# A change to a kernel

A Trainium2 kernel in Tile. Each change is traced through the code before it is run; then its result is given, and at the end why.

## The inputs

From the reference program:

~~~python
D_MODEL = 1024
BATCH = 1
SEQ = 1024
DEPTH = 1
DEC_BATCH = 1
DEC_SEQ = 32
PAST_LEN = 1024
CHUNK = 64
Q_BLOCK = 128
H_A = 8
D_NOPE = 64
D_ROPE = 32
D_VA = 64
D_CQ = 256
D_CKV = 256
ROPE_BASE = 10000.0
H_B = 4
D_HB = 64
W_B = H_B * 2 * D_HB
D_MIX = H_A * D_VA + W_B
D_IN = D_CQ + D_CKV + D_ROPE + 3 * W_B
D_FF = 2816
CONV_W = 3
D_PLE = 256
ALPHA = (2 * DEPTH) ** 0.25
BETA = (8 * DEPTH) ** -0.25
EPS = 1e-5
kernel_name = "hymba_mla_diffattn_convglu_stream_step"
_first_inputs = setup_inputs
_narrow_inputs = setup_inputs
~~~

The reference program's inputs, by name, type and shape:

~~~text
x_prompt: float32 [1, 1024, 1024]
x_sample: float32 [1, 32, 1024]
cache_ckv: float32 [1, 1, 1024, 256]
cache_krope: float32 [1, 1, 1024, 32]
cache_diff_k: float32 [1, 1, 1024, 4, 2, 64]
cache_diff_v: float32 [1, 1, 1024, 4, 128]
state_ffn_conv: float32 [1, 1, 2, 5632]
p_prompt: float32 [1, 1, 1024, 256]
p_sample: float32 [1, 1, 32, 256]
w_in: float32 [1, 1024, 2080]
g_cq: float32 [1, 256]
w_uq: float32 [1, 256, 768]
g_ckv: float32 [1, 256]
w_uk: float32 [1, 256, 512]
w_uv: float32 [1, 256, 512]
lambda_q1: float32 [1, 64]
lambda_k1: float32 [1, 64]
lambda_q2: float32 [1, 64]
lambda_k2: float32 [1, 64]
g_subln: float32 [1, 128]
w_o: float32 [1, 1024, 1024]
ln1_g: float32 [1, 1024]
ln1_b: float32 [1, 1024]
w_up: float32 [1, 1024, 5632]
conv_w: float32 [1, 3, 5632]
conv_b: float32 [1, 5632]
w_down: float32 [1, 2816, 1024]
ln2_g: float32 [1, 1024]
ln2_b: float32 [1, 1024]
w_ple_gate: float32 [1, 1024, 1024]
b_ple_gate: float32 [1, 1024]
w_ple_proj: float32 [1, 256, 1024]
~~~

## The kernel

This version passes the check below. Parts that the changes do not touch are left out, as marked.

~~~python
import math
from contextlib import ExitStack
import concourse.bass as bass
import concourse.tile as tile
from concourse import mybir
from concourse._compat import with_exitstack
F32 = mybir.dt.float32
F32R = mybir.dt.float32r
AF = mybir.ActivationFunctionType
ALU = mybir.AluOpType
AX = mybir.AxisListType
D = 1024
SEQ = 1024
DEC = 32
H_A = 8
H_B = 4
D_FF = 2816
NF = D_FF // 128
ALPHA = 2.0 ** 0.25
EPS = 1e-5
LAM_INIT = 0.8 - 0.6 * math.exp(-0.3 * 0)
SCALE_A = 96.0 ** -0.5
SCALE_B = 64.0 ** -0.5
BIG = 3.0e38
T = 1058
S0 = 1026
NB = ((0, 354), (354, 352), (706, 352))
TOK = [(t * 128, 128) for t in range(8)] + [(S0, DEC)]
@with_exitstack
def layer(ctx: ExitStack, tc: tile.TileContext, a, o):
    nc = tc.nc
    PE, ACT, DVE, POOL, SP = nc.tensor, nc.scalar, nc.vector, nc.gpsimd, nc.sync
    cpool = ctx.enter_context(tc.tile_pool(name="cpool", bufs=1))
    G = ctx.enter_context(tc.tile_pool(name="G", bufs=8))
    WP = ctx.enter_context(tc.tile_pool(name="WP", bufs=6))
    SL = ctx.enter_context(tc.tile_pool(name="SL", bufs=4))
    ST = ctx.enter_context(tc.tile_pool(name="ST", bufs=2))
    SM = ctx.enter_context(tc.tile_pool(name="SM", bufs=4))
    PM = ctx.enter_context(tc.tile_pool(name="PM", bufs=4, space=bass.MemoryType.PSUM))
    PD = ctx.enter_context(tc.tile_pool(name="PD", bufs=2, space=bass.MemoryType.PSUM))
    uid = [0]
    def nm(s):
        uid[0] += 1
        return f"{s}{uid[0]}"
    def gtile(shape, dt=F32R):
        return G.tile(shape, dt, tag="g", name=nm("g"))
    def pair(shape=(128, 2, T), dt=F32R):
        return WP.tile(list(shape), dt, tag="w", name=nm("w"))
    def slab(shape=(128, T), dt=F32):
        return SL.tile(list(shape), dt, tag="s", name=nm("s"))
    def stg(shape=(128, T)):
        return ST.tile(list(shape), F32, tag="t", name=nm("t"))
    def pm(shape=(128, 512)):
        return PM.tile(list(shape), F32, tag="m", name=nm("pm"))
    def pd(shape=(128, 1024)):
        return PD.tile(list(shape), F32, tag="d", name=nm("pd"))
    def small(n, dt=F32, tag=None, bufs=None):
        return SM.tile([128, n], dt, tag=tag or f"sm{n}", name=nm("sm"), bufs=bufs)
    def f(ap):
        return ap.bitcast(F32)
    def sub(eng, out, x, y):
        eng.tensor_tensor(out, x, y, ALU.subtract)
    def split(hi, lo, src, eng=None):
        ACT.copy(hi, src)
        sub(eng or DVE, lo, src, f(hi))
    gate = [None]
    def held(ins):
        if gate[0] is not None:
            tc.add_manual_dep(
                ins.ins,
                gate[0].ins.name,
                mybir.DependencyInfo(mybir.DependencyClass.NoSync, mybir.DependencyReason.DATA),
                reason="not ahead of its phase",
            )
        return ins
    def load(dst, src):
        return held(SP.dma_start(dst, src))
    def zero(ap):
        return held(POOL.memset(ap, 0.0))
    def scale(eng, out, x, s):
        return eng.tensor_scalar(out, x, s, 0.0, ALU.mult, ALU.add)
    def wload(srcs, n, eng=None):
        st = stg()
        for off, width, src in srcs:
            v = st[:, off : off + width]
            if len(src.shape) == 3:
                v = v.rearrange("p (a b) -> p a b", a=src.shape[1])
            load(v, src)
        w = pair()
        split(w[:, 0, :n], w[:, 1, :n], st[:, :n], eng)
        return w
    def three(ps, pairs):
        last = len(pairs) - 1
        for i, (sh, sl, mh, ml) in enumerate(pairs):
            PE.matmul(ps, sh, mh, start=(i == 0), stop=False)
            PE.matmul(ps, sh, ml, start=False, stop=False)
            PE.matmul(ps, sl, mh, start=False, stop=(i == last))
    def sample_rows(ps, st, wk, K, N):
        for k in range(K):
            hi, lo = wk(k)
            PE.matmul(ps[: 2 * DEC, :N], st(k), hi, start=(k == 0), stop=False)
            PE.matmul(ps[: 2 * DEC, :N], st(k), lo, start=False, stop=(k == K - 1))
    def compact(tiles, nk):
        d = small(512, F32R, tag="sam", bufs=1)[:, : nk * 64].rearrange("p (k h c) -> p k h c", k=nk, h=2)
        for i, g in enumerate(tiles):
            kk = min(2, nk - 2 * i)
            ACT.copy(d[:, 2 * i : 2 * i + kk], f(g[:, :kk, :, S0:T]))
        return d.rearrange("p k h c -> p k (h c)")
    def srow():
        return small(512, tag="srow", bufs=2)
    ident = cpool.tile([128, 128], F32, name="ident")
    SP.dma_start(ident, a["c_id"])
    neghalf = cpool.tile([128, 1], F32, name="neghalf")
    POOL.memset(neghalf, -0.5)
    def rstd(out, var, n, scale):
        v = small(n)
        w = v[: out.shape[0], :n]
        DVE.tensor_scalar(w, var, scale, EPS, ALU.mult, ALU.add)
        POOL.tensor_tensor(out, w, neghalf[: out.shape[0], 0:1].to_broadcast([out.shape[0], n]), ALU.pow)
    w_in = a["w_in"].rearrange("(k p) c -> p k c", p=128)
    xT = [gtile([128, 2, 2, T]) for _ in range(4)]
    for g in xT:
        POOL.memset(f(g[:, :, :, 1024:S0]), 0.0)
    def x_in(t):
        c0, n = TOK[t]
        st = stg()
        load(st[:n, :D], a["x_p"][c0 : c0 + n, :] if t < 8 else a["x_s"][:, :])
        for q in range(2):
            ps = pm((128, 4, 128))
            for j in range(4):
                k = 4 * q + j
                PE.transpose(ps[:, j, :n], st[:n, k * 128 : (k + 1) * 128], ident[:n, :n])
            for i in range(2):
                d = xT[2 * q + i]
                split(d[:, :, 0, c0 : c0 + n], d[:, :, 1, c0 : c0 + n], ps[:, 2 * i : 2 * i + 2, :n])
    def xs(k, hl, c0, n):
        return xT[k // 2][:, k % 2, hl, c0 : c0 + n]
    def feat_w(c):
        return wload([(0, 1024, w_in[:, :, c : c + 128])], 1024)
    def feat_block(w, dst, b):
        wv = w[:, :, :1024].rearrange("p h (k c) -> p h k c", k=8)
        c0, n = NB[b]
        ps = pm()
        three(ps[:, :n], [(wv[:, 0, k], wv[:, 1, k], xs(k, 0, c0, n), xs(k, 1, c0, n)) for k in range(8)])
        ACT.copy(dst[:, c0 : c0 + n], ps[:, :n])
    dk = gtile([128, 4, T], F32)
    dq = gtile([128, 4, T], F32)
    for t in (0, 1, 2):
        x_in(t)
# ... lines 150 to 174 left out
    def tok_tile(t, wk, N, out):
        c0, n = TOK[t]
        ps = pm()
        if t < 8:
            three(ps[:, :N], [(xs(k, 0, c0, n), xs(k, 1, c0, n), *wk(k)) for k in range(8)])
            out(ps[:, :N])
        else:
            sample_rows(ps, lambda k: xsam[:, k], wk, 8, N)
            s = srow()
            ACT.copy(s[:DEC, :N], ps[DEC : 2 * DEC, :N])
            DVE.tensor_tensor(s[:DEC, :N], ps[:DEC, :N], s[:DEC, :N], ALU.add)
            out(s[:DEC, :N])
    rows_s = cpool.tile([DEC, 1024], F32, name="rows_s", tag="x4")
# ... lines 188 to 199 left out
        def out_c(ps):
            n = ps.shape[0]
            junk = srow()
            ss = small(2)
            ACT.activation(junk[:n, :256], ps[:, :256], AF.Square, accum_out=ss[:n, 0:1])
            rstd(ss[:n, 1:2], ss[:n, 0:1], 1, 1.0 / 256.0)
            d = (cc[:, t] if t < 8 else cc_s)[:, which * 256 : (which + 1) * 256]
            DVE.scalar_tensor_tensor(d, ps[:, :256], ss[:n, 1:2], gbc[:n, which], ALU.mult, ALU.mult)
            if which:
                ACT.copy(kraw[:n, t], ps[:, 256:288])
                SP.dma_start(o["ckv_p"][t * 128 : (t + 1) * 128, :] if t < 8 else o["ckv_s"], d)
# ... lines 211 to 216 left out
    kr = cpool.tile([128, 9, 32], F32, name="kr")
# ... lines 218 to 229 left out
    lam = cpool.tile([128, 1], F32, name="lam")
# ... lines 231 to 234 left out
    ls = cpool.tile([128, 4], F32, name="ls")
# ... lines 236 to 241 left out
    g8 = cpool.tile([128, 128], F32, name="g8")
    load(g8, a["g_subln"].to_broadcast([128, 128]))
    scale(POOL, g8, g8, 1.0 - LAM_INIT)
    def dk_rows(t):
        c0, n = TOK[t]
        ps = pm((128, 4, 128))
        for h in range(4):
            PE.transpose(ps[:n, h], dk[:, h, c0 : c0 + n], ident)
        s = srow()
        ACT.copy(s[:n], ps[:n].rearrange("p h c -> p (h c)"))
        SP.dma_start(o["dk_p"][c0 : c0 + n, :] if t < 8 else o["dk_s"], s[:n])
    mixB = dq
    col = cpool.tile([128, 4], F32, name="col")
    load(col, a["c_col"])
    coef = cpool.tile([128, 1], F32, name="coef")
    DVE.tensor_scalar(coef, lam, col[:, 3:4], col[:, 2:3], ALU.mult, ALU.add)
    V = {}
    def sb_init():
        V["ds"] = slab()
        load(V["ds"][:, :1056], a["c_ds"])
        V["qbd"] = qbd = slab((128, 4, 2, 128), F32R)
        POOL.memset(f(qbd), 0.0)
        for h in range(4):
            for m in range(2):
                r = m * 64
                c = (h % 2) * 64 + m * 32
                split(qbd[r : r + 64, h, 0, c : c + 32], qbd[r : r + 64, h, 1, c : c + 32], dq[r : r + 64, h, S0:T])
        V["ptc"] = slab((128, 8, 128))
        V["ptl"] = cpool.tile([DEC, 128], F32, name="ptl", tag="ptl")
    def sb_keys(g, q):
        if q == 0:
            V["dkT"] = [pair() for _ in range(2)]
            for i in range(2):
                split(V["dkT"][i][:, 0, 1024:1056], V["dkT"][i][:, 1, 1024:1056], dk[:, 2 * g + i, S0:T])
        st = stg()
        load(st[:, :1024].rearrange("p (k c) -> p k c", k=4),
             a["cache_dk"].rearrange("(k p) c -> p k c", p=128)[:, 4 * q : 4 * q + 4, g * 256 : (g + 1) * 256])
        for i in range(2):
            ps = pm()
            for j in range(4):
                PE.transpose(ps[:, j * 128 : (j + 1) * 128], st[:, j * 256 + i * 128 : j * 256 + (i + 1) * 128], ident)
            cs = slice(512 * q, 512 * q + 512)
            split(V["dkT"][i][:, 0, cs], V["dkT"][i][:, 1, cs], ps)
    def sb_scores(g):
        sb = slab()
        st = small(8, tag="bst", bufs=4)
        qbd, dkT = V["qbd"], V["dkT"]
        for b in range(3):
            c = slice(352 * b, 352 * b + 352)
            ps = pm()
            three(ps[:, :352], [(qbd[:, 2 * g + i, 0], qbd[:, 2 * g + i, 1], dkT[i][:, 0, c], dkT[i][:, 1, c]) for i in range(2)])
            DVE.scalar_tensor_tensor(sb[:, c], V["ds"][:, c], col[:, g : g + 1], ps[:, :352], ALU.mult, ALU.add)
        DVE.reduce_max(st[:, 0:1], sb[:, :1056], AX.X)
        DVE.tensor_scalar(st[:, 1:2], st[:, 0:1], -SCALE_B, None, ALU.mult)
        ACT.activation(sb[:, :1056], sb[:, :1056], AF.Exp, bias=st[:, 1:2], scale=SCALE_B, accum_out=st[:, 2:3])
        DVE.reciprocal(st[:, 3:4], st[:, 2:3])
        DVE.tensor_tensor(st[:, 4:5], st[:, 3:4], coef, ALU.mult)
        scale(POOL, sb[:, :1056], sb[:, :1056], st[:, 4:5])
        V["sb"] = sb
    def sb_turn(g):
        sb = V["sb"]
        for k in range(9):
            n = 128 if k < 8 else DEC
            pt = pm()
            PE.transpose(pt[:n, :128], sb[:, k * 128 : k * 128 + n], ident)
            v = pt[:n, :128].rearrange("p (h m q) -> p h m q", h=2, m=2)
            d = V["ptc"][:, k, g * 64 : (g + 1) * 64] if k < 8 else V["ptl"][:, g * 64 : (g + 1) * 64]
            d = d.rearrange("p (h q) -> p h q", h=2)
            ACT.copy(d, v[:, :, 0])
            DVE.tensor_tensor(d, v[:, :, 1], d, ALU.add)
    def sb_values(k0):
        if k0 == 0:
            V["po"] = pd()
        st = stg()
        load(st[:, :1024].rearrange("p (k c) -> p k c", k=2),
             a["cache_dv"].rearrange("(k p) c -> p k c", p=128)[:, k0 : k0 + 2])
        for j in range(2):
            PE.matmul(V["po"][:, :512], V["ptc"][:, k0 + j], st[:, j * 512 : (j + 1) * 512], start=(k0 + j == 0), stop=False)
    def sb_end():
        po = V["po"]
        PE.matmul(po[:, :512], V["ptl"], dv_s, start=False, stop=True)
        ob = srow()[:, :128]
        for h in range(4):
            ACT.copy(ob[h * 32 : (h + 1) * 32], po[h * 32 : (h + 1) * 32, h * 128 : (h + 1) * 128])
        junk = srow()[:, :128]
        ss = small(2)
        ACT.activation(junk, ob, AF.Square, accum_out=ss[:, 0:1])
        rstd(ss[:, 1:2], ss[:, 0:1], 1, 1.0 / 128.0)
        DVE.scalar_tensor_tensor(ob, ob, ss[:, 1:2], g8, ALU.mult, ALU.mult)
        pt = pm()
        PE.transpose(pt[:, :128], ob, ident)
        ACT.copy(mixB[:, :, S0:T], pt[:, :128].rearrange("p (h q) -> p h q", h=4))
    steps = [sb_init]
    for g in range(2):
        steps += [lambda g=g: sb_keys(g, 0), lambda g=g: sb_keys(g, 1), lambda g=g: sb_scores(g)]
        steps += [lambda t=t: dk_rows(t) for t in (range(0, 4) if g == 0 else range(4, 9))]
        steps += [lambda g=g: sb_turn(g)]
    steps += [lambda k=k: sb_values(k) for k in range(0, 8, 2)]
    dv = gtile([128, 8, 512], F32)
    for blk in range(2):
        wd = [wload([(0, 1024, w_in[:, 4 * i : 4 * i + 4, 1568 + 256 * blk : 1824 + 256 * blk])], 1024) for i in range(2)]
        for t in (8, 0, 1, 2, 3, 4, 5, 6, 7):
            def out_dv(ps, t=t):
                d = dv[:, t] if t < 8 else dv_s
                ACT.copy(d[:, 256 * blk : 256 * blk + 256], ps)
                if blk:
                    SP.dma_start(o["dv_p"][t * 128 : (t + 1) * 128, :] if t < 8 else o["dv_s"], d)
            tok_tile(t, lambda k: tuple(wd[k // 4][:, hl, (k % 4) * 256 : (k % 4 + 1) * 256] for hl in (0, 1)), 256, out_dv)
            if steps:
                steps.pop(0)()
            if blk and steps:
                steps.pop(0)()
    for s in steps:
        s()
    sb_end()
    def softmax_rows(ps, bias, n, sc, out, mx):
        DVE.tensor_tensor_reduce(out, ps, bias, -sc, BIG, ALU.add, ALU.min, mx)
    def chunks(n):
        r = [(c, min(512, n - c)) for c in range(0, n, 512)]
        return [(c, max(w, 256)) for c, w in r]
    hooks = {}
    def hook(n, *fs):
        hooks.setdefault(n, []).extend(fs)
    bm, kq = {}, {}
    def prep_b(h):
        def bias():
            bm[h] = slab()
            if h == 0:
                load(bm[0][:, :1024], a["c_dist"])
            scale(POOL, bm[h][:, :1024], bm[max(h - 1, 0)][:, :1024], 0.25 if h else -2.0)
        def keys(m):
            r, q = m * 64, 64 - m * 64
            t4 = gtile([128, 4, T])
            K, Qh, Ql = t4[:, 0], t4[:, 1], t4[:, 2]
            ACT.copy(K[r : r + 64, :1024], dk[r : r + 64, h, :1024])
            scale(POOL, Qh[r : r + 64, :1024], dq[r : r + 64, h, :1024], 1.0)
            kq[h, m] = (K, Qh, Ql, t4)
        def low(m, c):
            r, q = m * 64, 64 - m * 64
            K, Qh, Ql, t4 = kq[h, m]
            cs = slice(c, c + 512)
            sub(DVE if h == 0 else POOL, Ql[r : r + 64, cs], dq[r : r + 64, h, cs], f(Qh[r : r + 64, cs]))
            sub(DVE if h == 0 else POOL, K[q : q + 64, cs], dk[r : r + 64, h, cs], f(K[r : r + 64, cs]))
            if c:
                SP.dma_start(f(t4[q : q + 64, 1:3, :1024]), f(t4[r : r + 64, 1:3, :1024]))
        return [lambda: (bias(), keys(0)), lambda: low(0, 0), lambda: low(0, 512), lambda: keys(1), lambda: low(1, 0), lambda: low(1, 512)]
    class UnitB:
        group = {}
        def __init__(self, h, i):
            self.h, self.i = h, i
        def front(self):
            h, i = self.h, self.i
            n = 128 * (i + 1)
            if i % 4 == 3:
                UnitB.group[h, i // 4] = small(16, tag="bss", bufs=3)
            ss = UnitB.group[h, i // 4]
            self.p = p2 = pair((128, 2, T), F32)
            st = small(8, tag="bst", bufs=4)
            for m in range(2):
                K, Qh, Ql, _ = kq[h, m]
                ps = pd()
                for c, w in chunks(n):
                    PE.matmul(ps[:, c : c + w], Qh[:, i * 128 : (i + 1) * 128], K[:, c : c + w], start=True, stop=False)
                    PE.matmul(ps[:, c : c + w], Ql[:, i * 128 : (i + 1) * 128], K[:, c : c + w], start=False, stop=True)
                softmax_rows(ps[:, :n], bm[h][:, 896 - 128 * i : 1024], n, SCALE_B, p2[:, m, :n], st[:, m : m + 1])
                acc = ss[:, i % 4 : i % 4 + 1] if m == 0 else st[:, 2:3]
                ACT.activation(p2[:, m, :n], p2[:, m, :n], AF.Exp, bias=st[:, m : m + 1], scale=-1.0, accum_out=acc)
            DVE.reciprocal(st[:, 3:4], st[:, 2:3])
            DVE.tensor_scalar(st[:, 4:5], ss[:, i % 4 : i % 4 + 1], st[:, 3:4], lam[:, 0:1], ALU.mult, ALU.mult)
            DVE.scalar_tensor_tensor(p2[:, 0, :n], p2[:, 1, :n], st[:, 4:5], p2[:, 0, :n], ALU.mult, ALU.add)
        def back(self):
            h, i, p2 = self.h, self.i, self.p
            ss = UnitB.group[h, i // 4]
            if i % 4 == 3:
                UnitB.po = pm((128, 4, 128))
            po = UnitB.po
            pT = slab((128, 8, 128))
            for k0 in range(0, i + 1, 4):
                kn = min(4, i + 1 - k0)
                pt = pm((128, 4, 128))
                for j in range(kn):
                    PE.transpose(pt[:, j], p2[:, 0, (k0 + j) * 128 : (k0 + j + 1) * 128], ident)
                ACT.copy(pT[:, k0 : k0 + kn], pt[:, :kn])
            ii = i % 4
            for k in range(i + 1):
                PE.matmul(po[:, ii], pT[:, k], dv[:, k, h * 128 : (h + 1) * 128], start=(k == 0), stop=(k == i))
            junk = srow()[:, :128]
            ACT.activation(junk, po[:, ii], AF.Square, accum_out=ss[:, 4 + ii : 5 + ii])
            if ii:
                return
            DVE.scalar_tensor_tensor(ss[:, 8:12], ss[:, 0:4], EPS, ss[:, 0:4], ALU.mult, ALU.mult)
            DVE.scalar_tensor_tensor(ss[:, 8:12], ss[:, 4:8], 1.0 / 128.0, ss[:, 8:12], ALU.mult, ALU.add)
            POOL.tensor_tensor(ss[:, 12:16], ss[:, 8:12], neghalf[:, 0:1].to_broadcast([128, 4]), ALU.pow)
            ob = small(512, tag="sam", bufs=1)
            for q in range(4):
                DVE.scalar_tensor_tensor(ob[:, q * 128 : (q + 1) * 128], po[:, q], ss[:, 12 + q : 13 + q], g8, ALU.mult, ALU.mult)
            hook(UnitB.step + 3, lambda: self.finish(ob))
        def finish(self, ob):
            h, half = self.h, self.i // 4
            pt = pm((128, 4, 128))
            for q in range(4):
                PE.transpose(pt[:, q], ob[:, q * 128 : (q + 1) * 128], ident)
            UnitB.last = ACT.copy(mixB[:, h, half * 512 : (half + 1) * 512], pt.rearrange("p a b -> p (a b)"))
    w_uq = a["w_uq"].rearrange("(k p) (h c) -> p k h c", p=128, c=96)
    w_uk = a["w_uk"].rearrange("(k p) c -> p k c", p=128)
    w_uv = a["w_uv"].rearrange("(k p) c -> p k c", p=128)
    SWAP = [(i + 16) % 32 for i in range(32)]
    L = {"vt": {}, "qrp": {}}
    def latent_in(t):
        if t == 0:
            L["cq"], L["ck"] = gtile([128, 2, 2, T]), gtile([128, 2, 2, T])
        c0, n = TOK[t]
        src = cc[:, t] if t < 8 else cc_s
        ps = pm((128, 4, 128))
        for j in range(4):
            PE.transpose(ps[:, j, :n], src[:, j * 128 : (j + 1) * 128], ident[:n, :n])
        for i, d in enumerate((L["cq"], L["ck"])):
            split(d[:, :, 0, c0 : c0 + n], d[:, :, 1, c0 : c0 + n], ps[:, 2 * i : 2 * i + 2, :n])
        if t == 8:
            for d in (L["cq"], L["ck"]):
                ACT.copy(d[:, :, :, 1024:S0], f(d[:, :, :, S0 : S0 + 2]))
    def weights_a(hf):
        h0 = 4 * hf
        L["wq"] = wload(
            [(256 * k, 256, w_uq[:, k, h0 : h0 + 4, 0:64]) for k in range(2)]
            + [(512 + 128 * k, 128, w_uq[:, k, h0 : h0 + 4, 64:96]) for k in range(2)],
            768,
        )
        L["wkv"] = wload(
            [(0, 512, w_uk[:, :, h0 * 64 : h0 * 64 + 256]), (512, 512, w_uv[:, :, h0 * 64 : h0 * 64 + 256])],
            1024,
        )
    def values(hf, t):
        if t == 0:
            L["vt"][hf] = gtile([128, 8, 4, 128])
        vt, wkv, ck = L["vt"][hf], L["wkv"], L["ck"]
        ps = pm()
        three(ps[:, :256], [(ck[:, k, 0, t * 128 : (t + 1) * 128], ck[:, k, 1, t * 128 : (t + 1) * 128],
                             wkv[:, 0, 512 + 256 * k : 768 + 256 * k], wkv[:, 1, 512 + 256 * k : 768 + 256 * k]) for k in range(2)])
        v = ps[:, :256].rearrange("p (h two c) -> p h two c", h=2, two=2)
        d = vt[:, t].rearrange("p (h two) c -> p h two c", two=2)
        for e in range(2):
            split(d[:, :, e, 64 * e : 64 * e + 64], d[:, :, e, 64 - 64 * e : 128 - 64 * e], v[:, :, e])
    def keys_init():
        L["QK"] = QK = [gtile([128, 2, 2, T]) for _ in range(2)]
        L["krs"] = krs = cpool.tile([128, DEC], F32R, name="krs")
        kps = pd()
        for t in range(8):
            PE.transpose(kps[:32, t * 128 : (t + 1) * 128], kr[:, t], ident)
        for e in range(2):
            split(QK[e][64:96, 1, 0, :1024], QK[e][64:96, 1, 1, :1024], kps[:32, :1024])
        kps = pm()
        PE.transpose(kps[:32, :DEC], kr[:DEC, 8], ident[:DEC, :DEC])
        ACT.copy(krs[0:32], kps[:32, :DEC])
        ACT.copy(krs[32:64], kps[:32, :DEC])
        sub(DVE, krs[64:96], kps[:32, :DEC], f(krs[0:32]))
        L["mixA"] = gtile([128, 4, T], F32)
        L["mask"] = slab()
        load(L["mask"][:, :1024], a["c_mask"])
        L["qsn"] = cpool.tile([128, 4, 64], F32, name="qs_nope", tag="y1")
        POOL.memset(L["qsn"], 0.0)
        L["qsr"] = cpool.tile([128, 2, 128], F32R, name="qs_rope", tag="y2")
    def rotary(hf):
        wq, cq = L["wq"], L["cq"]
        qrp = L["qrp"][hf] = pair()
        for c0, n in NB:
            tab = stg()
            load(tab[:, : 2 * n].rearrange("p (a c) -> p a c", a=2), a["c_rq"].rearrange("a p c -> p a c")[:, :, c0 : c0 + n])
            ps = pm()
            three(ps[:, :n], [(wq[:, 0, 512 + 128 * k : 640 + 128 * k], wq[:, 1, 512 + 128 * k : 640 + 128 * k],
                               cq[:, k, 0, c0 : c0 + n], cq[:, k, 1, c0 : c0 + n]) for k in range(2)])
            x, y = srow()[:, :n], srow()[:, :n]
            ACT.copy(y, ps[:, :n])
            DVE.tensor_tensor(x, ps[:, :n], tab[:, :n], ALU.mult)
            DVE.stream_shuffle(y, y, SWAP)
            POOL.tensor_tensor(y, y, tab[:, n : 2 * n], ALU.mult)
            DVE.tensor_tensor(x, x, y, ALU.add)
            split(qrp[:, 0, c0 : c0 + n], qrp[:, 1, c0 : c0 + n], x)
        for j in range(4):
            r = slice(32 * j, 32 * j + 32)
            for part, rows in ((0, 0), (1, 32), (0, 64)):
                ACT.copy(L["qsr"][rows : rows + 32, hf, 32 * j : 32 * j + 32], f(qrp[r, part, S0:T]))
    KB = ((0, 512), (512, 512))
    def prep_a(pr, park):
        hf, pp = pr // 2, pr % 2
        QK, qrp = L["QK"], L["qrp"][hf]
        if park:
            L["park"] = slab()
        j = 2 * pp
        SP.dma_start(f(QK[0][64:96, 0]), f(qrp[32 * j : 32 * j + 32]))
        if not park:
            SP.dma_start(f(QK[1][64:96, 0]), f(qrp[32 * j + 32 : 32 * j + 64]))
        for which in range(2):
            cT = L["ck"] if which else L["cq"]
            ww = L["wkv"] if which else L["wq"]
            for c0, n in KB if which else NB:
                ps = pm()
                three(ps[:, :n], [(ww[:, 0, 256 * k + 128 * pp : 256 * k + 128 * pp + 128],
                                   ww[:, 1, 256 * k + 128 * pp : 256 * k + 128 * pp + 128],
                                   cT[:, k, 0, c0 : c0 + n], cT[:, k, 1, c0 : c0 + n]) for k in range(2)])
                cs = slice(c0, c0 + n)
                split(QK[0][0:64, which, 0, cs], QK[0][0:64, which, 1, cs], ps[0:64, :n])
                if park:
                    ACT.copy(L["park"][64 * which : 64 * which + 64, cs], ps[64:128, :n])
                else:
                    split(QK[1][0:64, which, 0, cs], QK[1][0:64, which, 1, cs], ps[64:128, :n])
                if c0 + n == T:
                    for e in range(2):
                        r = slice(64 * e, 64 * e + 64)
                        ACT.copy(L["qsn"][r, pr, 32 * e : 32 * e + 32], ps[r, S0 - c0 : T - c0])
    def unpark(pr):
        hf, j = pr // 2, 2 * (pr % 2) + 1
        d, src = L["QK"][1], L["park"]
        SP.dma_start(f(d[64:96, 0]), f(L["qrp"][hf][32 * j : 32 * j + 32]))
        for which in range(2):
            s = src[64 * which : 64 * which + 64, :1024]
            h, l = d[0:64, which, 0, :1024], d[0:64, which, 1, :1024]
            scale(POOL, h, s, 1.0)
            if which:
                DVE.tensor_tensor(l, s, f(h), ALU.subtract)
            else:
                sub(POOL, l, s, f(h))
    class UnitA:
        pts = {}
        def __init__(self, h, i):
            self.h, self.i = h, i
        def front(self):
            h, i = self.h, self.i
            n = 128 * (i + 1)
            qk = L["QK"][h % 2]
            Q, K = qk[:96, 0], qk[:96, 1]
            self.p = p = slab() if i % 3 else stg()
            st = small(4, tag="ast", bufs=4)
            ps = pd()
            for c, w in chunks(n):
                three(ps[:, c : c + w], [(Q[:, 0, i * 128 : (i + 1) * 128], Q[:, 1, i * 128 : (i + 1) * 128],
                                          K[:, 0, c : c + w], K[:, 1, c : c + w])])
            softmax_rows(ps[:, :n], L["mask"][:, 896 - 128 * i : 1024], n, SCALE_A, p[:, :n], st[:, 0:1])
            ACT.activation(p[:, :n], p[:, :n], AF.Exp, bias=st[:, 0:1], scale=-1.0, accum_out=st[:, 1:2])
            DVE.reciprocal(st[:, 2:3], st[:, 1:2])
            UnitA.last = scale(POOL, p[:, :n], p[:, :n], st[:, 2:3])
        def back(self):
            h, i, p = self.h, self.i, self.p
            vt = L["vt"][h // 4]
            j, ib = divmod(i, 2)
            kt = 2 * (j + 1)
            if ib:
                UnitA.pts = [pair((128, 2, 4, 256)) for _ in range((kt + 3) // 4)]
            pts = UnitA.pts
            if i in (7, 3):
                UnitA.po = pm()
            po = UnitA.po
            for k0 in range(0, i + 1, 4):
                kn = min(4, i + 1 - k0)
                pt = pm((128, 4, 128))
                for jj in range(kn):
                    PE.transpose(pt[:, jj], p[:, (k0 + jj) * 128 : (k0 + jj + 1) * 128], ident)
                d = pts[k0 // 4]
                split(d[:, 0, :kn, 128 * ib : 128 * ib + 128], d[:, 1, :kn, 128 * ib : 128 * ib + 128], pt[:, :kn])
            if ib:
                POOL.memset(f(pts[-1][:, :, (kt - 1) % 4, 0:128]), 0.0)
                return
            c = 256 * (j % 2)
            for k in range(kt):
                for hl in range(2):
                    PE.matmul(po[:, c : c + 256], vt[:, k, h % 4], pts[k // 4][:, hl, k % 4],
                              start=(k == 0 and hl == 0), stop=(k == kt - 1 and hl == 1))
            if j % 2 == 0:
                e = h % 2
                own, oth = slice(64 * e, 64 * e + 64), slice(64 - 64 * e, 128 - 64 * e)
                d = L["mixA"][own, h // 2, 256 * j : 256 * j + 512]
                ACT.copy(d, po[oth])
                DVE.tensor_tensor(d, po[own], d, ALU.add)
    def sa_query():
        x = pair((128, 2, T), F32)
        L["wukT"] = wukT = x[:, 0, :1024].rearrange("p (a b) -> p a b", a=4)
        st = stg()
        load(st[:, :1024].rearrange("p (k c) -> p k c", k=2), w_uk)
        for k in range(2):
            ps = pm((128, 4, 128))
            for pr in range(4):
                PE.transpose(ps[:, pr], st[:, k * 512 + pr * 128 : k * 512 + pr * 128 + 128], ident)
            ACT.copy(wukT[:, :, k * 128 : (k + 1) * 128], ps)
        L["qab"] = qab = pair((128, 2, 2, 256))
        for k in range(2):
            ps = pm()
# ... lines 628 to 630 left out
    def sa_load():
        L["cth"] = gtile([128, 2, 2, T])
        g = gtile([128, 2, 2, T], F32)
        L["call"] = g[:, 0].rearrange("p a b -> p (a b)")[:, :2048].rearrange("p (k c) -> p k c", k=8)
        L["pta"] = g[:, 1].rearrange("p a b -> p (a b)")[:, :2048].rearrange("p (k c) -> p k c", k=8)
        load(L["call"], a["cache_ckv"].rearrange("(k p) c -> p k c", p=128))
    def sa_keys(k):
        cth, call = L["cth"], L["call"]
        for q in range(2):
            ps = pm()
            for j in range(4):
                PE.transpose(ps[:, j * 128 : (j + 1) * 128], call[:, 4 * q + j, k * 128 : (k + 1) * 128], ident)
            split(cth[:, k, 0, 512 * q : 512 * q + 512], cth[:, k, 1, 512 * q : 512 * q + 512], ps)
        ACT.copy(cth[:, k, :, 1024:1056], f(L["ck"][:, k, :, S0:T]))
    def sa_rotary():
        crs = stg()[:, :256].rearrange("p (k c) -> p k c", k=8)
        load(crs, a["cache_kr"].rearrange("(k p) c -> p k c", p=128))
        krc = L["krc"] = pair()[:, 0]
        kps = pd()
        for t in range(8):
            PE.transpose(kps[:32, t * 128 : (t + 1) * 128], crs[:, t], ident)
        ACT.copy(krc[0:32, :1024], kps[:32])
        ACT.copy(krc[32:64, :1024], kps[:32])
        sub(DVE, krc[64:96, :1024], kps[:32], f(krc[0:32, :1024]))
        ACT.copy(krc[:96, 1024:1056], f(L["krs"][:96]))
        L["ptal"] = cpool.tile([DEC, 256], F32, name="ptal", tag="ptl")
    def sa_scores(g):
        sb = L["sb", g] = slab()
        st = small(8, tag="bst", bufs=4)
        gs = slice(128 * g, 128 * g + 128)
        qab, cth, krc = L["qab"], L["cth"], L["krc"]
        for b in range(3):
            c = slice(352 * b, 352 * b + 352)
            ps = pm()
            PE.matmul(ps[:, :352], L["qsr"][:96, g], krc[:96, c], start=True, stop=False)
            for k in range(2):
                PE.matmul(ps[:, :352], qab[:, k, 0, gs], cth[:, k, 0, c], start=False, stop=False)
                PE.matmul(ps[:, :352], qab[:, k, 0, gs], cth[:, k, 1, c], start=False, stop=False)
                PE.matmul(ps[:, :352], qab[:, k, 1, gs], cth[:, k, 0, c], start=False, stop=(k == 1))
            ACT.copy(sb[:, c], ps[:, :352])
        DVE.reduce_max(st[:, 0:1], sb[:, :1056], AX.X)
        DVE.tensor_scalar(st[:, 1:2], st[:, 0:1], -SCALE_A, None, ALU.mult)
        ACT.activation(sb[:, :1056], sb[:, :1056], AF.Exp, bias=st[:, 1:2], scale=SCALE_A, accum_out=st[:, 2:3])
        DVE.reciprocal(st[:, 3:4], st[:, 2:3])
        scale(POOL, sb[:, :1056], sb[:, :1056], st[:, 3:4])
    def sa_turn(g):
        sb = L["sb", g]
        gs = slice(128 * g, 128 * g + 128)
        for k0 in range(0, 8, 4):
            pt = pm((128, 4, 128))
            for j in range(4):
                PE.transpose(pt[:, j], sb[:, (k0 + j) * 128 : (k0 + j + 1) * 128], ident)
            ACT.copy(L["pta"][:, k0 : k0 + 4, gs], pt)
        pt = pm()
        PE.transpose(pt[:DEC, :128], sb[:, 1024:1056], ident)
        ACT.copy(L["ptal"][:, gs], pt[:DEC, :128])
    def sa_values(k):
        if k == 0:
            L["ola"] = srow()
        ps = pm()
        for j in range(8):
            PE.matmul(ps[:, :256], L["call"][:, j, k * 128 : (k + 1) * 128], L["pta"][:, j], start=(j == 0), stop=False)
        PE.matmul(ps[:, :256], cc_s[:, 256 + k * 128 : 384 + k * 128], L["ptal"], start=False, stop=True)
        ACT.copy(L["ola"][:, k * 256 : (k + 1) * 256], ps[:, :256])
    def sa_end():
        wv = stg()
        load(wv[:, :1024].rearrange("p (k c) -> p k c", k=2), w_uv)
        ola = L["ola"]
        ps = pm()
        for pr in range(4):
            for k in range(2):
                PE.matmul(ps[:, pr * 64 : pr * 64 + 64], wv[:, k * 512 + pr * 128 : k * 512 + pr * 128 + 128],
                          ola[:, k * 256 + pr * 64 : k * 256 + pr * 64 + 64], start=(k == 0), stop=(k == 1))
        v = ps[:, :256].rearrange("p (pr e q) -> p pr e q", pr=4, e=2)
        for e in range(2):
            ACT.copy(L["mixA"][64 * e : 64 * e + 64, :, S0:T], v[64 * e : 64 * e + 64, :, e])
    units = [UnitB(h, i) for h in range(4) for i in range(7, -1, -1)]
    units += [UnitA(h, i) for h in range(8) for i in range(7, -1, -1)]
    def open_gate():
        gate[0] = UnitB.last
    for h in range(3):
        for k, st in enumerate(prep_b(h + 1)):
            hook(8 * h + 1 + k, st)
    for t in range(9):
        hook(24 + t // 2, lambda t=t: latent_in(t))
    hook(24, open_gate, lambda: weights_a(0))
    hook(27, keys_init)
    hook(28, lambda: rotary(0))
    hook(30, lambda: prep_a(0, False))
    for t in range(8):
        hook(31, lambda t=t: values(0, t))
    for pr in range(1, 4):
        base = 32 + 16 * pr
        if pr == 2:
            hook(base - 14, lambda: weights_a(1))
            for t in range(8):
                hook(base - 12 + t // 2, lambda t=t: values(1, t))
            hook(base - 8, lambda: rotary(1))
        hook(base - 5, lambda pr=pr: prep_a(pr, True))
        hook(base + 3, lambda pr=pr: unpark(pr))
    for n, s in enumerate((sa_load, sa_query, lambda: sa_keys(0), lambda: sa_keys(1), sa_rotary, lambda: sa_scores(0),
                           lambda: sa_scores(1), lambda: sa_turn(0), lambda: sa_turn(1), lambda: sa_values(0), lambda: sa_values(1), sa_end)):
        hook(84 + n, s)
    for st in prep_b(0):
        st()
    LAG = 3
    for n in range(len(units) + LAG):
        UnitB.step = n
        for s in hooks.get(n, ()):
            s()
        if n < len(units):
            units[n].front()
        if n >= LAG:
            units[n - LAG].back()
    mixA = L["mixA"]
    gate[0] = UnitA.last
    acc = [gtile([128, 4, 1024], F32) for _ in range(2)]
    acc_s = cpool.tile([DEC, 1024], F32, name="acc_s", tag="x4")
    def arow(t):
        return acc[t // 4][:, t % 4] if t < 8 else acc_s
    hT = [gtile([128, 2, 2, T]) for _ in range(4)]
    order = (8, 7, 6, 5, 4, 3, 2, 1, 0)
    def mix_in(t):
        c0, n = TOK[t]
        for i in range(4):
            src = (mixA if i < 2 else mixB)[:, 2 * (i % 2) : 2 * (i % 2) + 2, c0 : c0 + n]
            split(hT[i][:, :, 0, c0 : c0 + n], hT[i][:, :, 1, c0 : c0 + n], src)
    mix_in(8)
    msam = compact(hT, 8)
    w_o = a["w_o"].rearrange("(k p) c -> p k c", p=128)
    lng = slab()
    lnb = slab()
    load(lng[:, :D], a["ln1_g"].to_broadcast([128, D]))
    load(lnb[:, :D], a["ln1_b"].to_broadcast([128, D]))
    def hs(k, hl, c0, n):
        return hT[k // 2][:, k % 2, hl, c0 : c0 + n]
    def proj_rows(t, wk, N, K=8, st=hs):
        c0, n = TOK[t]
        ps = pm()
        if t < 8:
            three(ps[:, :N], [(st(k, 0, c0, n), st(k, 1, c0, n), *wk(k)) for k in range(K)])
            return ps[:, :N], None
        sample_rows(ps, lambda k: msam[:, k], wk, K, N)
        return ps[:DEC, :N], ps[DEC : 2 * DEC, :N]
    def wo_block(c, N):
        return [wload([(0, 1024, w_o[:, i * (1024 // N) : (i + 1) * (1024 // N), c : c + N])], 1024) for i in range(8 * N // 1024)]
    def wo_at(ws, N):
        per = 1024 // N
        return lambda k: tuple(ws[k // per][:, hl, (k % per) * N : (k % per + 1) * N] for hl in (0, 1))
    def residual(t, c, N, ps, ps2, x):
        n = TOK[t][1]
        d = arow(t)[:n, c : c + N]
        DVE.scalar_tensor_tensor(d, x, ALPHA, ps, ALU.mult, ALU.add)
        if ps2 is not None:
            lo = small(512, tag="srow", bufs=2)
            ACT.copy(lo[:n, :N], ps2)
            DVE.tensor_tensor(d, d, lo[:n, :N], ALU.add)
    def xload(t, c, N):
        n = TOK[t][1]
        st = stg()
        load(st[:n, :N], a["x_p"][t * 128 : (t + 1) * 128, c : c + N] if t < 8 else a["x_s"][:, c : c + N])
        return st[:n, :N]
    def norm(r, n, g, b):
        bs = small(12, tag="bn")
        mv = small(4, tag="mv")
        for i in range(2):
            DVE.bn_stats(bs[:n, 6 * i : 6 * i + 6], r[:, 512 * i : 512 * i + 512])
        DVE.bn_aggr(mv[:n, 0:2], bs[:n].rearrange("p (a b) -> p a b", a=2))
        rstd(mv[:n, 2:3], mv[:n, 1:2], 1, 1.0)
        DVE.tensor_scalar(r, r, mv[:n, 0:1], mv[:n, 2:3], ALU.subtract, ALU.mult)
        POOL.tensor_tensor(r, r, g[:n, :D], ALU.mult)
        POOL.tensor_tensor(r, r, b[:n, :D], ALU.add)
# ... lines 803 to 812 left out
    def h_rows(t):
        x = xload(t, 512, 512)
        for i in (2, 3):
            ps, ps2 = proj_rows(t, wo_at(wb[i], 256), 256)
            residual(t, 256 * i, 256, ps, ps2, x[:, 256 * (i - 2) : 256 * (i - 1)])
        norm(arow(t)[: TOK[t][1]], TOK[t][1], lng, lnb)
    def h_cols(t):
        c0, n = TOK[t]
        r = arow(t)[:n]
        ps = pd((128, 8, 128))
        for j in range(8):
            PE.transpose(ps[:, j, :n], r[:, j * 128 : (j + 1) * 128], ident[:n, :n])
        for i in range(4):
            d = hT[i]
            split(d[:, :, 0, c0 : c0 + n], d[:, :, 1, c0 : c0 + n], ps[:, 2 * i : 2 * i + 2, :n])
        scale(POOL, r, r, ALPHA)
    NM = 2 * NF
    cp = cpool.tile([128, 6, NM], F32, name="cp", tag="y1")
# ... lines 831 to 838 left out
    ucol = cpool.tile([128, 4, NM], F32, name="ucol", tag="y2")
    w_up = a["w_up"].rearrange("(k p) c -> p k c", p=128)
    w_dn = a["w_down"].rearrange("(k p) c -> p k c", p=128)
    def up_w(m):
        return wload([(0, 1024, w_up[:, :, m * 128 : (m + 1) * 128])], 1024)
    def up_block(w, U, b):
        wv_ = w[:, :, :1024].rearrange("p h (k c) -> p h k c", k=8)
        c0, n = NB[b]
        ps = pm()
        three(ps[:, :n], [(wv_[:, 0, k], wv_[:, 1, k], hs(k, 0, c0, n), hs(k, 1, c0, n)) for k in range(8)])
        ACT.copy(U[:, 2 + c0 : 2 + c0 + n], ps[:, :n])
    def up_slab():
        U = slab((128, T + 2))
        held(POOL.memset(U[:, 0:2], 0.0))
        return U
    def conv(m, U):
        ACT.copy(U[:, S0 : S0 + 2], cp[:, 4:6, m])
        POOL.tensor_copy(ucol[:, 0:2, m], U[:, 1024:1026])
        POOL.tensor_copy(ucol[:, 2:4, m], U[:, T : T + 2])
        z = slab()
        DVE.tensor_scalar(z, U[:, 0:T], cp[:, 0, m : m + 1], cp[:, 3, m : m + 1], ALU.mult, ALU.add)
        for j in (1, 2):
            DVE.scalar_tensor_tensor(z, U[:, j : j + T], cp[:, j, m : m + 1], z, ALU.mult, ALU.add)
        return z
    def up(m):
        w = up_w(m)
        U = up_slab()
        for b in (2, 1, 0):
            up_block(w, U, b)
        return conv(m, U)
    groups = [list(range(i, min(i + 4, NF))) for i in range(0, NF, 4)]
    acts = {}
    UnitF = [None]
    def glu(fi, zg=None):
        zg = up(fi) if zg is None else zg
        ACT.activation(zg, zg, AF.Gelu)
        zv = up(NF + fi)
        UnitF[0] = DVE.tensor_tensor(zg, zg, zv, ALU.mult)
        return zg
    def keep(fi, zg):
        if fi % 2 == 0:
            acts[fi // 2] = gtile([128, 2, 2, T])
        d = acts[fi // 2][:, fi % 2]
        split(d[:, 0], d[:, 1], zg)
# ... lines 883 to 885 left out
        at = lambda i: acts[fs[i] // 2][:, fs[i] % 2]
# ... lines 887 to 897 left out
    def wdown(fs):
        return [wload([(0, 1024, w_dn[:, fi])], 1024) for fi in fs]
    NLAG = 2
# ... lines 901 to 917 left out
    def down(fs, ws):
        asam = compact([acts[fi // 2] for fi in fs[::2]], len(fs))
        for t in order:
            for c in (0, 512):
                down_rows(t, fs, ws, c, asam)
# ... lines 923 to 936 left out
        st = stg()
# ... lines 938 to 959 left out
    def p_in(t):
        c0, n = TOK[t]
        st = stg()
        load(st[:n, :256], a["p_p"][t * 128 : (t + 1) * 128, :] if t < 8 else a["p_s"])
        ps = pm((128, 4, 128))
        for k in range(2):
            PE.transpose(ps[:, k, :n], st[:n, k * 128 : (k + 1) * 128], ident[:n, :n])
        for k in range(2):
            split(pT[k][:, 0, c0 : c0 + n], pT[k][:, 1, c0 : c0 + n], ps[:, k, :n])
    h2 = {}
    def y_norm(t):
        for c in (0, 512):
            down_rows(t, fs, ws, c, asam)
        norm(arow(t)[: TOK[t][1]], TOK[t][1], tabs[:, 0], tabs[:, 1])
    def y_cols(t):
        n = TOK[t][1]
        r = arow(t)[:n]
        h2[t] = [slab((128, 8, 128), F32R) for _ in range(2)]
        ps = pd((128, 8, 128))
        for j in range(8):
            PE.transpose(ps[:, j, :n], r[:, j * 128 : (j + 1) * 128], ident[:n, :n])
        split(h2[t][0][:, :, :n], h2[t][1][:, :, :n], ps[:, :, :n])
# ... lines 982 to 1005 left out
_NAMES = {
# ... lines 1007 to 1019 left out
_OUTS = [
# ... lines 1021 to 1061 left out
def kernel(**inputs):
# ... lines 1063 to 1071 left out
    for k, v in data.items():
        arrays[f"in_{k}"] = v
        a[k] = nc.dram_tensor(f"in_{k}", v.shape, _mybir.dt.from_np(v.dtype), kind="ExternalInput").ap()
    for k, s, _ in _OUTS:
        o[k] = nc.dram_tensor(f"out_{k}", s, F32, kind="ExternalOutput").ap()
# ... lines 1077 to 1081 left out
~~~

## The check

Each version is built for the chip and then run in the instruction-level simulator with its race detector on. The run must end, and the outputs must be finite and agree with the reference within bounds. A version can fail by a data race, a semaphore race, a deadlock, NaN or inf, wrong values, a read of memory that it has not written, or a refusal by the build. The simulator fills memory that was never written with NaN and refuses most reads of bytes that still belong to an earlier tile. Tile gives a tile its slot at its first write; tiles of one tag take their slots in the order in which the code first writes them, while other ready work may be reordered; a deadlock over slots is found when the kernel is built.

## Change 1, to the kernel above

~~~diff
--- before.py
+++ after.py
@@ -79,16 +79,20 @@
         return held(POOL.memset(ap, 0.0))
     def scale(eng, out, x, s):
         return eng.tensor_scalar(out, x, s, 0.0, ALU.mult, ALU.add)
-    def wload(srcs, n, eng=None):
+    def stage(srcs):
         st = stg()
         for off, width, src in srcs:
             v = st[:, off : off + width]
             if len(src.shape) == 3:
                 v = v.rearrange("p (a b) -> p a b", a=src.shape[1])
             load(v, src)
+        return st
+    def parts(st, n, eng=None):
         w = pair()
         split(w[:, 0, :n], w[:, 1, :n], st[:, :n], eng)
         return w
+    def wload(srcs, n, eng=None):
+        return parts(stage(srcs), n, eng)
     def three(ps, pairs):
         last = len(pairs) - 1
         for i, (sh, sl, mh, ml) in enumerate(pairs):
@@ -317,7 +321,7 @@
              a["cache_dv"].rearrange("(k p) c -> p k c", p=128)[:, k0 : k0 + 2])
         for j in range(2):
             PE.matmul(V["po"][:, :512], V["ptc"][:, k0 + j], st[:, j * 512 : (j + 1) * 512], start=(k0 + j == 0), stop=False)
-    def sb_end():
+    def sb_sum():
         po = V["po"]
         PE.matmul(po[:, :512], V["ptl"], dv_s, start=False, stop=True)
         ob = srow()[:, :128]
@@ -328,15 +332,47 @@
         ACT.activation(junk, ob, AF.Square, accum_out=ss[:, 0:1])
         rstd(ss[:, 1:2], ss[:, 0:1], 1, 1.0 / 128.0)
         DVE.scalar_tensor_tensor(ob, ob, ss[:, 1:2], g8, ALU.mult, ALU.mult)
+        V["ob"] = ob
+    def sb_end():
         pt = pm()
-        PE.transpose(pt[:, :128], ob, ident)
+        PE.transpose(pt[:, :128], V["ob"], ident)
         ACT.copy(mixB[:, :, S0:T], pt[:, :128].rearrange("p (h q) -> p h q", h=4))
+    bm, kq = {}, {}
+    def prep_b(h):
+        def bias():
+            bm[h] = slab()
+            if h == 0:
+                load(bm[0][:, :1024], a["c_dist"])
+            scale(POOL, bm[h][:, :1024], bm[max(h - 1, 0)][:, :1024], 0.25 if h else -2.0)
+        def keys(m):
+            r, q = m * 64, 64 - m * 64
+            if h:
+                t4 = gtile([128, 4, T])
+                K, Q = t4[:, 0], t4[:, 1:3]
+            else:
+                if m == 0:
+                    V["k0"] = pair()
+                K, Q = V["k0"][:, m], pair()
+            Qh, Ql = Q[:, 0], Q[:, 1]
+            ACT.copy(K[r : r + 64, :1024], dk[r : r + 64, h, :1024])
+            scale(POOL, Qh[r : r + 64, :1024], dq[r : r + 64, h, :1024], 1.0)
+            kq[h, m] = (K, Qh, Ql, Q)
+        def low(m, c):
+            r, q = m * 64, 64 - m * 64
+            K, Qh, Ql, Q = kq[h, m]
+            cs = slice(c, c + 512)
+            sub(DVE if h == 0 else POOL, Ql[r : r + 64, cs], dq[r : r + 64, h, cs], f(Qh[r : r + 64, cs]))
+            sub(DVE if h == 0 else POOL, K[q : q + 64, cs], dk[r : r + 64, h, cs], f(K[r : r + 64, cs]))
+            if c:
+                SP.dma_start(f(Q[q : q + 64, :, :1024]), f(Q[r : r + 64, :, :1024]))
+        return [lambda: (bias(), keys(0)), lambda: low(0, 0), lambda: low(0, 512), lambda: keys(1), lambda: low(1, 0), lambda: low(1, 512)]
     steps = [sb_init]
     for g in range(2):
         steps += [lambda g=g: sb_keys(g, 0), lambda g=g: sb_keys(g, 1), lambda g=g: sb_scores(g)]
         steps += [lambda t=t: dk_rows(t) for t in (range(0, 4) if g == 0 else range(4, 9))]
         steps += [lambda g=g: sb_turn(g)]
     steps += [lambda k=k: sb_values(k) for k in range(0, 8, 2)]
+    steps += prep_b(0)
     dv = gtile([128, 8, 512], F32)
     for blk in range(2):
         wd = [wload([(0, 1024, w_in[:, 4 * i : 4 * i + 4, 1568 + 256 * blk : 1824 + 256 * blk])], 1024) for i in range(2)]
@@ -353,7 +389,7 @@
                 steps.pop(0)()
     for s in steps:
         s()
-    sb_end()
+    sb_sum()
     def softmax_rows(ps, bias, n, sc, out, mx):
         DVE.tensor_tensor_reduce(out, ps, bias, -sc, BIG, ALU.add, ALU.min, mx)
     def chunks(n):
@@ -362,29 +398,6 @@
     hooks = {}
     def hook(n, *fs):
         hooks.setdefault(n, []).extend(fs)
-    bm, kq = {}, {}
-    def prep_b(h):
-        def bias():
-            bm[h] = slab()
-            if h == 0:
-                load(bm[0][:, :1024], a["c_dist"])
-            scale(POOL, bm[h][:, :1024], bm[max(h - 1, 0)][:, :1024], 0.25 if h else -2.0)
-        def keys(m):
-            r, q = m * 64, 64 - m * 64
-            t4 = gtile([128, 4, T])
-            K, Qh, Ql = t4[:, 0], t4[:, 1], t4[:, 2]
-            ACT.copy(K[r : r + 64, :1024], dk[r : r + 64, h, :1024])
-            scale(POOL, Qh[r : r + 64, :1024], dq[r : r + 64, h, :1024], 1.0)
-            kq[h, m] = (K, Qh, Ql, t4)
-        def low(m, c):
-            r, q = m * 64, 64 - m * 64
-            K, Qh, Ql, t4 = kq[h, m]
-            cs = slice(c, c + 512)
-            sub(DVE if h == 0 else POOL, Ql[r : r + 64, cs], dq[r : r + 64, h, cs], f(Qh[r : r + 64, cs]))
-            sub(DVE if h == 0 else POOL, K[q : q + 64, cs], dk[r : r + 64, h, cs], f(K[r : r + 64, cs]))
-            if c:
-                SP.dma_start(f(t4[q : q + 64, 1:3, :1024]), f(t4[r : r + 64, 1:3, :1024]))
-        return [lambda: (bias(), keys(0)), lambda: low(0, 0), lambda: low(0, 512), lambda: keys(1), lambda: low(1, 0), lambda: low(1, 512)]
     class UnitB:
         group = {}
         def __init__(self, h, i):
@@ -460,17 +473,19 @@
         if t == 8:
             for d in (L["cq"], L["ck"]):
                 ACT.copy(d[:, :, :, 1024:S0], f(d[:, :, :, S0 : S0 + 2]))
-    def weights_a(hf):
-        h0 = 4 * hf
-        L["wq"] = wload(
-            [(256 * k, 256, w_uq[:, k, h0 : h0 + 4, 0:64]) for k in range(2)]
-            + [(512 + 128 * k, 128, w_uq[:, k, h0 : h0 + 4, 64:96]) for k in range(2)],
-            768,
+    def stage_q(hf):
+        hs_ = slice(4 * hf, 4 * hf + 4)
+        L["sq"] = stage(
+            [(256 * k, 256, w_uq[:, k, hs_, 0:64]) for k in range(2)]
+            + [(512 + 128 * k, 128, w_uq[:, k, hs_, 64:96]) for k in range(2)]
         )
-        L["wkv"] = wload(
-            [(0, 512, w_uk[:, :, h0 * 64 : h0 * 64 + 256]), (512, 512, w_uv[:, :, h0 * 64 : h0 * 64 + 256])],
-            1024,
-        )
+    def stage_kv(hf):
+        cs = slice(256 * hf, 256 * hf + 256)
+        L["skv"] = stage([(0, 512, w_uk[:, :, cs]), (512, 512, w_uv[:, :, cs])])
+    def parts_q():
+        L["wq"] = parts(L["sq"], 768)
+    def parts_kv():
+        L["wkv"] = parts(L["skv"], 1024)
     def values(hf, t):
         if t == 0:
             L["vt"][hf] = gtile([128, 8, 4, 128])
@@ -496,8 +511,10 @@
         ACT.copy(krs[32:64], kps[:32, :DEC])
         sub(DVE, krs[64:96], kps[:32, :DEC], f(krs[0:32]))
         L["mixA"] = gtile([128, 4, T], F32)
-        L["mask"] = slab()
-        load(L["mask"][:, :1024], a["c_mask"])
+        L["mask"] = SM.tile([128, 1024], mybir.dt.bfloat16, tag="sam", name="mask", bufs=1)
+        st = stg()
+        load(st[:, :1024], a["c_mask"])
+        POOL.tensor_copy(L["mask"], st[:, :1024])
         L["qsn"] = cpool.tile([128, 4, 64], F32, name="qs_nope", tag="y1")
         POOL.memset(L["qsn"], 0.0)
         L["qsr"] = cpool.tile([128, 2, 128], F32R, name="qs_rope", tag="y2")
@@ -570,7 +587,7 @@
             n = 128 * (i + 1)
             qk = L["QK"][h % 2]
             Q, K = qk[:96, 0], qk[:96, 1]
-            self.p = p = slab() if i % 3 else stg()
+            self.p = p = slab() if i % 4 else stg()
             st = small(4, tag="ast", bufs=4)
             ps = pd()
             for c, w in chunks(n):
@@ -706,6 +723,7 @@
             ACT.copy(L["mixA"][64 * e : 64 * e + 64, :, S0:T], v[64 * e : 64 * e + 64, :, e])
     units = [UnitB(h, i) for h in range(4) for i in range(7, -1, -1)]
     units += [UnitA(h, i) for h in range(8) for i in range(7, -1, -1)]
+    hook(4, sb_end)
     def open_gate():
         gate[0] = UnitB.last
     for h in range(3):
@@ -713,7 +731,9 @@
             hook(8 * h + 1 + k, st)
     for t in range(9):
         hook(24 + t // 2, lambda t=t: latent_in(t))
-    hook(24, open_gate, lambda: weights_a(0))
+    hook(24, open_gate, lambda: stage_q(0), lambda: stage_kv(0))
+    hook(26, parts_q)
+    hook(27, parts_kv)
     hook(27, keys_init)
     hook(28, lambda: rotary(0))
     hook(30, lambda: prep_a(0, False))
@@ -722,17 +742,17 @@
     for pr in range(1, 4):
         base = 32 + 16 * pr
         if pr == 2:
-            hook(base - 14, lambda: weights_a(1))
+            hook(base - 14, lambda: stage_kv(1))
+            hook(base - 12, parts_kv, lambda: stage_q(1))
+            hook(base - 10, parts_q)
             for t in range(8):
-                hook(base - 12 + t // 2, lambda t=t: values(1, t))
+                hook(base - 11 + t // 2, lambda t=t: values(1, t))
             hook(base - 8, lambda: rotary(1))
         hook(base - 5, lambda pr=pr: prep_a(pr, True))
         hook(base + 3, lambda pr=pr: unpark(pr))
     for n, s in enumerate((sa_load, sa_query, lambda: sa_keys(0), lambda: sa_keys(1), sa_rotary, lambda: sa_scores(0),
                            lambda: sa_scores(1), lambda: sa_turn(0), lambda: sa_turn(1), lambda: sa_values(0), lambda: sa_values(1), sa_end)):
         hook(84 + n, s)
-    for st in prep_b(0):
-        st()
     LAG = 3
     for n in range(len(units) + LAG):
         UnitB.step = n
~~~

### Trace

1. The diff, in order.
   - `wload` splits into `stage` (tag `t`, 2 slots) and `parts` (tag `w`, 6 slots).
   - `sb_end` splits into `sb_sum`, which keeps `V["ob"]` (tag `srow`, 2 slots), and `sb_end`, now hooked at 4.
   - `prep_b` moves up. Head 0 now uses three `pair()` tiles, its DMA takes `Q`, and `prep_b(0)` joins `steps`.
   - `weights_a` becomes `stage_q`, `stage_kv`, `parts_q`, `parts_kv`, with hooks at 24, 26, 27 and at 50, 52, 54. `values(1, t)` starts at 53.
   - `L["mask"]` becomes bf16 [128, 1024], tag `sam`, bufs=1, filled by POOL from an `stg`.
   - `UnitA.front` takes `stg()` for `i % 4 == 0` in place of `i % 3 == 0`.

2. `stage`/`parts`: does `wload` still do the same work? `parts(stage(srcs), n, eng)` issues the same loads, then the same `pair` and `split`. It is equal.

3. `V["ob"]`: can its `srow` slot be lost or stall the ring?
   - `sb_sum` writes `ob`, then `junk`. Next comes `junk` in `back(0)` at n=3, then the transpose in `sb_end` at n=4.
   - If `back(0)`'s `junk` gets `ob`'s slot, it waits for that transpose.
   - The transpose needs only a `pm` slot. At n=3 the tag holds `po` and `pt`, and `pt` is freed by an ACT copy that does not need `junk`. There is no ring, and `mixB[:, :, S0:T]` is read only in `mix_in`.

4. `prep_b(0)` in `steps`: are all its steps run, and on written data?
   - The list has 1 + 8 + 9 + 4 + 6 = 28 entries. The loop pops 9 + 18 = 27, and `for s in steps` runs the last, `low(1, 512)`.
   - `dk` and `dq` were filled earlier, since `sb_init` and `dk_rows` read them.
   - For m=0, `K` rows 0:64 get the high part and 64:128 the low part. `Qh` and `Ql` rows 0:64 are written, and the DMA of `Q[0:64, :, :1024]` fills rows 64:128. For m=1 the halves are mirrored.
   - `chunks(n)` reads at most column 1024, so every column is written.

5. Tag `w` with head 0 in it: is there a cycle?
   - In block 1, `wd` holds 2 slots, and `k0` and two `Q` hold 3. `dkT` ends with `sb_scores(1)`. That makes 5 of 6.
   - In the units, the three tiles live to front(7), leaving 3 slots for `p2`. front(3) needs unit 0's slot, which `back(0)` frees.
   - `back(0)` uses `m` and `s` tiles and nothing of front(3). It may run ahead, so this only delays.
   - `bm[0]` needs a slab. `ds` and `qbd` end with `sb_scores(1)`, so one is free.

6. Staging slots: at n=24 `sq` and `skv` take both `t` slots.
   - UnitB uses no `stg`. `parts_q` at 26 and `parts_kv` at 27 free them before the `stg` in `keys_init`, which is hooked after `parts_kv` in the same list.
   - Second half: `skv` at 50; unit 51 (i=4) takes the other slot. `parts_kv` at 52 frees the first, then `stage_q(1)` takes one, read at 54. Unit 51's `back` comes at 54.
   - `L["wkv"]` is replaced at 52. Its old users, `prep_a(0)` at 30, `values(0)` at 31 and `prep_a(1)` at 43, are past. `values(1, 0)` at 53 reads the new one. This closes.

7. Mask operand: are size and engine legal? bf16 × 1024 is 2048 bytes, the same as 512 F32. POOL reads and writes SBUF only. DVE reads the mask as a second input beside PSUM `ps`, so just one input is PSUM. The mask's values are set in `_constants`, left out, so their bf16 rounding is not judged.

8. Tag `sam`, one slot: who else uses it while the mask lives?
   - The mask's first write is `POOL.tensor_copy(L["mask"], st[:, :1024])` at n=27. Its readers are `softmax_rows(ps[:, :n], L["mask"][...])` in every `UnitA.front`, n=32 to 95.
   - `UnitB.back` at `i % 4 == 0` runs `ob = small(512, tag="sam", bufs=1)`. Unit indices are 8h + 7 − i, so i=4 and i=0 are units 8h+3 and 8h+7, with backs at 8h+6 and 8h+10.
   - The backs come at n = 6, 10, 14, 18, 22, 26, 30, 34, each with its `finish` three steps later.

9. Before the mask: `ob` from n=26 is read by `finish` at 29. The mask's first write waits for that. `finish` needs a `pm` tile and `ob`; neither depends on the mask, whose first reader is at 32. This only delays.

10. After the mask: `ob` of unit 27 is first written at n=30, after the mask in code order, into the same single slot.
   - It needs the mask's release, and the release depends on all accessors, the last being UnitA 95's `front`.
   - Can those fronts all run without this `ob`? `finish(ob)` at n=33 allocates `pt = pm(...)`, whose first write is `PE.transpose(pt[:, q], ob[...], ident)`. That waits for `ob`.
   - Tiles of tag `m` are first written in code order, so every later `pm` tile waits behind it. These include the transposes of unit 31's `back` at 34, of UnitA's first `back` at 35, and `prep_a(1, True)` at 43.
   - UnitA fronts need `slab()` or `stg()` for `p`, released only by the transposes in `back`. Those need `pm`. With 4 slabs and 2 staging slots, at most a few units could go on.
   - Heads 2 and up also need new `QK` data, which `prep_a` makes through `pm`.

11. Could the order be swapped so `ob` goes first? Same-tag first writes keep code order, and the mask's comes at 27, before 30. Could the mask be released before n=95? Its tile object stays in `L["mask"]` and is never reallocated. Neither escape exists.
   - The ring is: `ob` (30) → mask release → fronts to 95 → `p` slots → `pm` tiles → `finish`'s `pt` (33) → `ob`. It does not depend on timing.

12. The `i % 4` choice: `stg` for i=4 and 0, slabs for the other six. Fronts at n to n+3 hold at most 3 slabs and 1 staging tile, so it adds no block of its own.

13. Weighing: the `w`, `t`, `srow` and head 0 moves close. The mask in the single `sam` slot meets two later `ob` tiles of head 3 while all of UnitA still has to read it. That cycle over slots is certain on every schedule and would be found at the build, before any value is computed. The forecast is a deadlock.

Verdict before the run: it deadlocks (chance of passing: 3 in 100).

### Result

The version deadlocked.

~~~text
DeadlockException: Deadlock detected!
Tile sm570_3813 (needed by I-3814, InstTensorScalarPtr from kernel.py::450) is waiting for a slot of tag 'sam' of pool 'SM' (bufs=1); all of that tag's slots are held by mask_3514.
Tile pd618_4049 (needed by I-4050, InstMatmult from kernel.py::99) is waiting for a slot of tag 'd' of pool 'PD' (bufs=2); all of that tag's slots are held by pd603_3990, pd610_4018.
If the tiles on a line above must be live at the same time, raise bufs= for their tag or give some of them another tag.
  line 1097, in kernel: with _tile.TileContext(nc, schedule_with_timeline_sim=True) as tc:
~~~

## Trying a fix

Step 10 found it: sm570_3813 is the `ob` of unit 27, and mask_3514 holds the one `sam` slot. The pd618_4049 wait behind pd603_3990 and pd610_4018 follows. Only head 3's two `ob` tiles come after the mask, so they need another place; `srow` adds no bytes.

~~~diff
--- before.py
+++ after.py
@@ -446,5 +446,5 @@
             DVE.scalar_tensor_tensor(ss[:, 8:12], ss[:, 4:8], 1.0 / 128.0, ss[:, 8:12], ALU.mult, ALU.add)
             POOL.tensor_tensor(ss[:, 12:16], ss[:, 8:12], neghalf[:, 0:1].to_broadcast([128, 4]), ALU.pow)
-            ob = small(512, tag="sam", bufs=1)
+            ob = srow() if h == 3 else small(512, tag="sam", bufs=1)
             for q in range(4):
                 DVE.scalar_tensor_tensor(ob[:, q * 128 : (q + 1) * 128], po[:, q], ss[:, 12 + q : 13 + q], g8, ALU.mult, ALU.mult)
~~~

The `ob` tiles of units 27 and 31 now live in `srow`, from 30 to 33 and 34 to 37. Only one-slot `junk` tiles meet them; `rotary`, which needs two slots, runs at 28 and 56. Heads 0 to 2 finish with `sam` by 29, and `compact` needs it after unit 95. Remaining risks are the mask's rounding to bf16 and a later slab wait, at 90, which should only delay. Chance of passing: 80 in 100.

The patched version passed the check.

The run confirms that the cycle over the `sam` slot is gone, that no second fault was hidden behind it, and that the mask's rounding to bf16 stays within the bounds; the patched version was not run on a chip. The patch cures the fault and keeps the whole change. It gives up one of the two `srow` slots while an `ob` of head 3 is live, so `junk` tiles share the other.

## Why change 1 failed

The deciding rule is the order over slots given with the check: first writes of one tag keep code order, and a slot passes on only after the last use of its tile. In the earlier passing kernel the mask was a `slab()`, so while the units ran `sam` held only short-lived `ob` tiles, none of which waited for the end of `UnitA`.

On a chip. The build stops while the instructions are being ordered, so no program exists and nothing reaches a chip.

The trace in hindsight. The forecast of a deadlock and its cause were right; steps 8 and 10 decided it. Step 10 followed the block through `m` and `p` tiles and did not name tag `d`, which the message adds as a consequence. Step 7 left the mask's rounding to bf16 open because `_constants` is left out; the patched version keeps that mask and passes, so the rounding stays within bounds. It also keeps head 0 in three `pair()` tiles, the staged weights, the delayed `sb_end` and the lag of three, so what steps 3, 5, 6 and 12 say of these was run to the end.

To carry over. When a long-lived tile is moved into a tag, list every later first write under that tag up to the tile's last reader, including those of a lagged stage still finishing. If such a write finds no other slot, and the readers need work that waits for it, through its data or through the order of first writes under another tag, the build deadlocks.
